# A change to a kernel

A Trainium2 kernel in raw Bass. Each change is traced through the code before it is run; then its result is given, and at the end why.

## The inputs

From the reference program:

~~~python
D_MODEL = 1024
BATCH = 1
SEQ = 256
DEPTH = 1
NSA_HEADS = 8
NSA_KV_GROUPS = 2
NSA_GROUP = NSA_HEADS // NSA_KV_GROUPS
NSA_HEAD_DIM = 64
ROPE_DIM = NSA_HEAD_DIM // 4
ROPE_THETA = 500000.0
CMP_BLOCK = 32
CMP_STRIDE = 16
CMP_HIDDEN = 256
SLC_BLOCK = 64
SLC_TOPK = 16
WINDOW = 512
Q_BLOCK = 128
RET_HEADS = 4
RET_QK_DIM = 128
RET_V_DIM = 256
RET_CHUNK = 128
RET_ROPE_THETA = 10000.0
D_FF = 2816
CONV_WIDTH = 3
EPS = 1e-6
NEG = -1e30
NSA_Q_W = NSA_HEADS * NSA_HEAD_DIM
NSA_KV_W = NSA_KV_GROUPS * NSA_HEAD_DIM
RET_QK_W = RET_HEADS * RET_QK_DIM
RET_V_W = RET_HEADS * RET_V_DIM
IN_SPLITS = (NSA_Q_W, 6 * NSA_KV_W, 3 * NSA_HEADS, RET_QK_W, RET_QK_W, RET_V_W, RET_V_W, 2 * D_MODEL)
IN_PROJ_W = sum(IN_SPLITS)
DEPTH_2 = 2
N_HEADS_A = 8
D_COMP_A = 32
D_V_A = 2 * D_COMP_A
WIDTH_A = N_HEADS_A * D_V_A
ROPE_DIMS = D_COMP_A // 4
WIDTH_B = 512
CONV_WIDTH_2 = 31
N_GROUPS_C = 4
GROUP_C = 128
WIDTH_C = N_GROUPS_C * GROUP_C
N_BRANCH = 3
def setup_inputs(seed=0):
    out = dict(first_inputs(seed))
    for name, value in second_inputs(seed + 1).items():
        if name != "x":
            out[name + "_2"] = value
    return out
def setup_inputs(seed=0):
    import zlib
    import numpy as np
    out = dict(_drawn_inputs(seed))
    spreads = {}
    factors = {'cmp_pe_k': 8.0,
     'cmp_pe_v': 8.0,
     'ret_gn_w': 6.322,
     'norm_ffn_w': 2.777,
     'ffn_conv_b': 4.691,
     'qnorm_g_2': 5.899,
     'knorm_g_2': 6.627,
     'lambda_q1_2': 8.0,
     'lambda_q2_2': 5.48,
     'subln_g_2': 6.386,
     'conv_b_2': 3.434,
     'conv_ln_g_2': 5.611,
     'conv_ln_b_2': 6.351,
     'b_gate_2': 8.0,
     'norm2_g_2': 3.185}
    for name, (base, spread) in spreads.items():
        noise = np.random.default_rng([zlib.crc32(name.encode()), seed]).standard_normal(out[name].shape)
        drawn = base * np.exp(spread * noise) if base else spread * noise
        out[name] = jnp.asarray(drawn.astype(out[name].dtype))
    for name, factor in factors.items():
        out[name] = (out[name] * factor).astype(out[name].dtype)
    return out
~~~

## The kernel

This version passes the check below. Parts that the changes do not touch are left out, as marked.

~~~python
import math
from contextlib import ExitStack
import numpy as np
import concourse.bass as bass
from concourse import mybir
F32 = mybir.dt.float32
R32 = mybir.dt.float32r
BF16 = mybir.dt.bfloat16
ALU = mybir.AluOpType
ACT = mybir.ActivationFunctionType
AXX = mybir.AxisListType.X
D = 1024
S = 256
EPS = 1e-6
NEG = -1e30
FF = 2816
NFT = FF // 128
CW = 2048
NRAW, NHI, AHEAD = 6, 4, 3
# ... lines 20 to 95 left out
    def wait_ge(self, sem, value):
        if self.passed.get(sem, 0) < value:
            self.passed[sem] = value
            self.op.wait_ge(SEM.get(sem), value)
# ... lines 100 to 103 left out
    def at(self, sem, *names, by=1):
        self.now[sem] += by
        self.name(sem, *names)
        return SEM.get(sem), by
# ... lines 108 to 111 left out
    def on(self, *name):
        return ("d_out", 0) if self.known is None else self.known[name]
# ... lines 114 to 123 left out
        before, self.holds[b], self.of[name] = self.holds[b], name, b
# ... lines 125 to 147 left out
def half(n):
    return slice(n * 512, n * 512 + 512)
def tok(tt):
    return slice(tt * 128, tt * 128 + 128)
# ... lines 152 to 159 left out
        for tt in range(2):
# ... lines 161 to 163 left out
    for tt in range(2):
# ... lines 165 to 170 left out
def held_steps(u, late):
    c = UNITS[u]
    yield "split", c[1], 0, 0, 0
    for n in range(16):
        tt, kg = n // 8, n % 8
# ... lines 176 to 178 left out
        yield "mul", c[kg // 4], kg % 4, kg, tt
        if n == 11 and late:
            yield "split", c[1] + AHEAD, 0, 0, 0
        if kg == 7:
            yield "out", c[1], 0, 0, tt
PLAN, UNITS = chunk_plan()
POOL_LO = {i for l in range(2) for u in (*(f"g{l}_{f}" for f in GATES[1:]), f"pc{l}_0", f"pc{l}_1") for i in UNITS[u]}
POOL_LO |= {UNITS[f"{w}{l}"][1] for w in "kq" for l in range(2)}
POOL_LO |= {i for f in range(3, NFT, 2) for i in UNITS[f"up0_{f}"]}
def width(i):
    return PLAN[i][4] * len(PLAN[i][2])
class Tiles:
    pass
def place(nc, ctx):
    t = Tiles()
    base = 16640
    def at(name, kb, shape, dt=F32):
        n = int(np.prod(shape[1:])) * (2 if dt == BF16 else 4)
        assert base + int(kb * 1024) + n <= 229344, name
        return nc.alloc_sbuf_tensor_at(name, shape, dt, offset=base + int(kb * 1024))
    t.raw = [at(f"raw{i}", 8 * i, [128, CW]) for i in range(NRAW)]
# ... lines 200 to 207 stand in the diff
    t.idb = at("idb", p0, [128, 128], BF16)
    t.mkb = at("mkb", p0 + 0.25, [128, 128], BF16)
    t.st = at("st", p0 + 0.5, [128, 512])
    p = p0 + 2.5
    assert p <= 119, p
    t.xn = [at(f"xn{i}", p + 74 + 4 * i, [128, D]) for i in range(2)]
    t.oah = at("oah", p, [128, 4, S], R32)
    t.oal = at("oal", p + 4, [128, 4, S], R32)
    n0 = p + 8
    t.qkv = [at(f"qkv{i}", n0 + 5.25 * i, [128, 1304]) for i in range(2)]
    t.qT = at("qT", n0 + 10.5, [128, 4, S])
    t.kT = at("kT", n0 + 30.5, [128, 2, 2, S])
    t.Ex = [at(f"Ex{i}", (n0 + 16.5, n0 + 18.5, n0 + 80)[i], [128, 2, S]) for i in range(3)]
# ... lines 221 to 224 left out
    t.Swh = at("Swh", n0 + 16.5, [128, 36, 32], R32)
    t.Swl = at("Swl", n0 + 21, [128, 36, 32], R32)
# ... lines 227 to 251 left out
    t.orh = at("orh", n0 + 16, [128, 8, S], R32)
    t.orl = at("orl", n0 + 24, [128, 8, S], R32)
    t.orr = [at(f"orr{i}", n0 + 32 + 4 * i, [128, D]) for i in range(2)]
    t.mh = [at("mh", r0, [128, 8, S], R32)]
    t.ml = [at("ml", r0 + 8, [128, 8, S], R32)]
    t.mg = [at("mg", r0 + 16, [128, 8, S])]
    t.ghi = at("ghi", p, [128, NFT, S], R32)
    t.glo = at("glo", p + 22, [128, NFT, S], R32)
# ... lines 260 to 265 left out
    t.ath, t.atl, t.cvh, t.cvl, t.frh, t.frl = (
        at(n, p + 4 * j, [128, 4, S], R32) for j, n in enumerate(("ath", "atl", "cvh", "cvl", "frh", "frl")))
    t.gm2 = at("gm2", p + 24, [128, 24, S])
    z = p + 48
    t.kh, t.kl = (at(n, z + a, [128, 4, S], R32) for n, a in (("kh", 0), ("kl", 4)))
    t.kst = at("kst", p, [128, 4, 4, S], R32)
    t.qst = at("qst", p + 24, [128, 8, 2, S], R32)
# ... lines 273 to 277 left out
    t.qh, t.ql = (at(n, y + a, [128, 4, S], R32) for n, a in (("qh", 6), ("ql", 20)))
# ... lines 279 to 288 left out
    t.mh.append(at("mh2", z, [128, 8, S], R32))
    t.ml.append(at("ml2", z + 8, [128, 8, S], R32))
    t.mg.append(at("mg2", z + 16, [128, 8, S]))
    t.osq = at("osq", y, [128, D])
    t.psum = ctx.enter_context(nc.psum_tensor("ps", [128, 8, 512], F32))
    t.ps = [t.psum[:, i, :] for i in range(8)]
    t.pb, t.sc, t.tp, t.ob = t.ps[0:4], t.ps[4:6], t.ps[6], t.ps[7]
# ... lines 296 to 299 left out
def weights(i, tile):
    kk = PLAN[i][4]
    return tile[:, 0:width(i)].rearrange("p (k n) -> p k n", k=kk)
# ... lines 303 to 305 left out
def sp_program(sp, t, ev, d):
    at, on = ev.at, ev.on
# ... lines 308 to 310 left out
    def load(sem, dst, src, *names):
        sp.op.dma_start(dst, src).then_inc(*at(sem, *names, by=16))
    def load_raw(i):
        if i >= NRAW:
            sp.wait_ge(*on("used", i - NRAW))
        src = d["in_w"][offs[i]:offs[i + 1]].rearrange("(p n) -> p n", p=128)
        if i < 2:
            for k in range(4):
                load(f"d_{('first', 'second')[i]}{k}", t.raw[i][:, half(k)], src[:, half(k)], ("raw", i, k))
            return
        load(f"d_raw{i % NRAW}", t.raw[i % NRAW][:, 0:width(i)], src, ("raw", i))
    def row(i):
        return d["in_rows"][i:i + 1, :].to_broadcast([128, D])
    def stack_k(l):
        for tt in range(2):
            sp.wait_ge(*on("free", ("k", l, "T", tt)))
        sp.wait_ge(*on("k rest zero", l))
        for j in range(4):
            for r, src in enumerate((t.kh, t.kh, t.kl)):
                load("d_k", t.kst[32 * r:32 * r + 32, j, :, :].bitcast(F32), src[32 * j:32 * j + 32, :, :].bitcast(F32),
                     *([("k stack", l)] * (j + r == 5)))
    def stack_q(l):
        for tt in range(2):
            sp.wait_ge(*on("free", ("q", l, "T", tt)))
        for j in range(4):
            for r, src in enumerate((t.qh, t.ql, t.qh)):
                load(f"d_q{j}", t.qst[32 * r:32 * r + 32, j:8:4, :, :].rearrange("p g c s -> p g (c s)").bitcast(F32),
                     src[32 * j:32 * j + 32, :, :].rearrange("p (g c) s -> p g (c s)", g=2).bitcast(F32),
                     *([("q stack", l, j)] * (r == 2)))
    load("d_x0", t.x[:, 0, :], d["in_x"][0:128, :], ("x", "in", 0, 0), ("x", "in", 0, 1))
    load("d_small", t.sm[:, 0:NEARLY], d["in_small"][:, 0:NEARLY], ("small",))
    for i in range(len(PLAN)):
        if i == 1:
            load("d_x1", t.x[:, 1, :], d["in_x"][128:256, :], ("x", "in", 1, 0), ("x", "in", 1, 1))
        if i == 4:
            load("d_gain", t.gain[:, :], row(NORMS["n3"][1]), ("gain", "n3"))
        if i == 3:
            load("d_small2", t.sm[:, NEARLY:NSMALL], d["in_small"][:, NEARLY:NSMALL], ("small2",))
        if i == UNITS["up1_0"][0]:
            sp.wait_ge(*on("xn", "n3", 1, 1))
            load("d_gain", t.gain[:, :], row(NORMS["n5"][1]), ("gain", "n5"))
        if i == 8:
            sp.wait_ge(*on("h", "n0", 1, 1))
            load("d_dec", t.dec[:, :, :], d["in_dec"], ("dec",))
            load("d_ctab", t.ctab[:, :, :], d["in_ctab"], ("ctab",))
        if i == 30:
            sp.wait_ge(*on("nsa ends", "pe"))
            sp.wait_ge(*on("nsa ends", "dve"))
            load("d_gnw", t.gnw[:, :], row(7), ("gnw",))
        if i == 45:
            sp.wait_ge(*on("up starts", 0, "pe"))
            load("d_gf", t.gain_f[:, :], row(2), ("gain", "f3"))
        for l in range(2):
            if i == UNITS[f"xf{l}"][0]:
                sp.wait_ge(*on("q ends", l, "pe"))
                load("d_cs", t.csT[:, :, :], d["in_cs"], ("cs", l))
                load("d_cd", t.cdT[:, :, :], d["in_cd"], ("cd", l))
            if i == UNITS[f"g{l}_{GATES[1]}"][0]:
                stack_k(l)
# ... lines 370 to 379 stand in the diff
    ident = small(t, "ident")
    w2 = [small(t, n).rearrange("p (h d) -> p h d", h=2) for n in ("w2k", "w2v")]
    def take_bank(name):
        b, before = pb.take(name)
        if before:
            pe.wait_ge(*on("free", before))
        return b
    def signalled(ins, names, sem="pe_weights"):
        if names:
            ins.then_inc(*at(sem, *names))
    def mul3(o, sh, sl, mh, ml, start, stop, names=()):
        pe.op.matmul(o, sh, mh, start=start, stop=False, skip_group_check=True)
        pe.op.matmul(o, sh, ml, start=False, stop=False, skip_group_check=True)
        signalled(pe.op.matmul(o, sl, mh, start=False, stop=stop, skip_group_check=True), names)
    def product(o, a, b, start=True, stop=True, names=()):
        signalled(pe.op.matmul(o, a, b, start=start, stop=stop, skip_group_check=True), names, "pe_small")
    def fixed_bank(name, b):
        before = pb.fix(name, b)
# ... lines 398 to 400 left out
    def turned(name, after, src, n, b=None):
# ... lines 402 to 404 left out
        for j in range(n):
            ins = pe.op.transpose(t.ps[b][:, j * 128:j * 128 + 128], src[:, j * 128:j * 128 + 128], ident)
        ins.then_inc(*at("pe_turned", name))
    def rows(u, hi, lo, data=None, walk=None, hooks=None):
        b = {}
        for what, i, k, kg, tt in walk or rows_steps(u):
            if what == "at" and i in (hooks or {}):
                hooks[i]()
            if what == "mul":
                pe.wait_ge(*on("lo", i, k) if i < 2 else on("lo", i))
                if data:
                    pe.wait_ge(*on(*data(kg, tt)))
                if kg == 0:
                    b[tt] = take_bank((u, tt))
                n = len(PLAN[i][2])
                wh, wl = weights(i, t.whi[i % NHI]), weights(i, t.wlo[i % NRAW])
                ends = [("got", u, tt)] if kg == 7 else []
                if tt == 1 and k == 3:
                    ends.append(("used", i))
                mul3(t.pb[b[tt]][:, 0:n], hi[:, kg, tok(tt)], lo[:, kg, tok(tt)], wh[:, k, :], wl[:, k, :],
                     kg == 0, kg == 7, ends)
            elif what == "step":
                yield
    def feats(u, hi, lo, nk, data=None):
        i = UNITS[u][0]
        wh, wl = weights(i, t.whi[i % NHI]), weights(i, t.wlo[i % NRAW])
        pe.wait_ge(*on("lo", i))
        pairs = len(PLAN[i][2]) // 256
        for p in range(pairs):
            for k in range(nk):
# ... lines 435 to 439 left out
                for f in range(2):
                    o = t.pb[b][:, f * S:f * S + S]
                    c = p * 256 + f * 128
                    first, last = k == 0 and f == 0, k == nk - 1
                    pe.op.matmul(o, wh[:, k, c:c + 128], hi[:, k, :], start=first, stop=False, skip_group_check=True)
                    pe.op.matmul(o, wh[:, k, c:c + 128], lo[:, k, :], start=False, stop=False, skip_group_check=True)
                    ins = pe.op.matmul(o, wl[:, k, c:c + 128], hi[:, k, :], start=False, stop=last,
                                       skip_group_check=True)
                if last:
                    ins.then_inc(*at("pe_weights", ("got", u, p), *([("used", i)] if p == pairs - 1 else [])))
                yield
    def wide_feats(u, b, data):
        i = UNITS[u][0]
        wh, wl = weights(i, t.whi[i % NHI]), weights(i, t.wlo[i % NRAW])
        pe.wait_ge(*on("lo", i))
        for f in range(2):
            fixed_bank((u, f), b + f)
        for k in range(8):
            for w in data(k):
# ... lines 459 to 465 stand in the diff
                ins.then_inc(*at("pe_weights", ("got", u, 0), ("used", i)))
            yield
    def norm_turned(norm, tt, halves=(0, 1)):
        for h in halves:
            turned(("xT", norm, tt, h), [("xn", norm, tt, h)], t.xn[tt][:, half(h)], 4,
                   None if norm == "n0" else 4 + 2 * tt + h)
    def heads_turned(name, src, nblk, after, banks=None):
        for tt in range(2):
            for g in range(nblk // 4):
                turned((name, tt, g), [after(tt)], src[tt][:, half(g)], 4, banks and banks[tt])
    def x_turned(norm, tt, h):
        for k, n, b in late_groups(tt, h):
            turned(("xT", norm, tt, k), [("x", NORMS[norm][0], tt, h)], t.x[:, tt, k * 128:(k + n) * 128], n, b)
    def late_row(norm):
        for tt in range(2):
            pe.wait_ge(*on("rs wide", norm, tt))
        b = fixed_bank(("rsT", norm), 5)
        for tt in range(2):
            ins = pe.op.transpose(t.ps[b][:, tok(tt)], t.xn[tt][:, 0:128], ident)
# ... lines 485 to 488 left out
    for _ in range(52):
        pe.op.matmul(t.ob[:, 0:128], t.zero[:, :], t.zero[:, :], start=True, stop=True, skip_group_check=True)
    pe.wait_ge(*on("small"))
    norm_turned("n0", 0)
    h = t.hhi, t.hlo
# ... lines 494 to 498 left out
    for tt in range(2):
# ... lines 500 to 511 left out
    for tt in range(2):
# ... lines 513 to 516 left out
    for kv, u in enumerate(("cmpk", "cmpv")):
        for w in (("Sw split",), ("Swl ident",)):
            pe.wait_ge(*on(*w))
        for c, i in enumerate(UNITS[u]):
            wh, wl = weights(i, t.whi[i % NHI]), weights(i, t.wlo[i % NRAW])
            pe.wait_ge(*on("lo", i))
            for j in range(8):
                jj = slice((kv * 16 + c * 8 + j) * 32, (kv * 16 + c * 8 + j) * 32 + 128)
                sh, sl = (s_[:, :, :].rearrange("p j c -> p (j c)")[:, jj] for s_ in (t.Swh, t.Swl))
                ends = [("used", i)] if j == 7 else []
                if c == 1 and j == 7:
                    ends.append(("got", u))
                mul3(t.sc[kv][:, 0:256], sh, sl, wh[:, j, :], wl[:, j, :], c == 0 and j == 0, c == 1 and j == 7, ends)
            if kv != c:
                ret_turned("qr", kv)
    for tt in range(2):
# ... lines 533 to 541 left out
    for j in range(4):
        ins = pe.op.transpose(t.ps[b][:, j * 32:j * 32 + 30], t.Hs[0:30, j * 128:j * 128 + 128], ident[0:30, 0:30])
# ... lines 544 to 547 left out
    for gr in range(2):
        for hf in range(2):
            product(t.sc[1][gr * 64:gr * 64 + 64, 0:15], w2[0][:, hf, :], t.Hg[:, 0, hf, gr * 15:gr * 15 + 15],
                    hf == 0, hf == 1, [("kc",)] * (gr + hf == 2))
    steps(g, 1)
    pe.wait_ge(*on("Hr"))
    for hf in range(2):
# ... lines 555 to 577 left out
        tt, hd = units[u]
# ... lines 579 to 600 left out
        tt, hd = units[u]
# ... lines 602 to 613 left out
        for tt in range(2):
# ... lines 615 to 632 left out
    def retention():
        for hd in range(6):
# ... lines 635 to 657 left out
            if hd == 0:
                heads_turned("oaT", t.oa, 4, lambda tt: ("oa", tt))
                ev.name("pe_turned", ("nsa ends", "pe"))
# ... lines 661 to 665 left out
    ev.name("pe_turned", ("ret ends", "pe"))
# ... lines 667 to 670 left out
    def part_of(us, hi, lo, data):
        chunks = UNITS[us[0]] + UNITS[us[1]]
        banks = {}
        def part(n, ks, tt):
            i = chunks[n]
            wh, wl = weights(i, t.whi[i % NHI]), weights(i, t.wlo[i % NRAW])
            group = us[n // 2], tt
            for k in ks:
                kg = n % 2 * 4 + k
                pe.wait_ge(*on("lo", i))
                pe.wait_ge(*on(*data(kg, tt)))
                if kg == 0:
                    banks[group] = take_bank(group)
                ends = [("got", *group)] if kg == 7 else []
                if tt and k == 3:
                    ends.append(("used", i))
                mul3(t.ps[banks[group]][:, :], hi[:, kg, tok(tt)], lo[:, kg, tok(tt)], wh[:, k, :], wl[:, k, :],
                     kg == 0, kg == 7, ends)
        return part
    def to_x(u, m, norm):
        part = part_of(sum_units(u), t.mh[m], t.ml[m], lambda kg, tt: ("mixed", u, kg // 2 * 2))
# ... lines 692 to 694 left out
        for tt in range(2):
# ... lines 696 to 704 left out
    def ffn(n, norm, after):
        ev.name("pe_turned", ("up starts", n, "pe"))
        for f in range(NFT):
# ... lines 708 to 717 left out
        def down(i, k, kg, tt, hf, ends=()):
            pe.wait_ge(*on("lo", i))
            pe.wait_ge(*on("g", n, kg))
            wh, wl = weights(i, t.whi[i % NHI]), weights(i, t.wlo[i % NRAW])
            if kg == 0:
                banks[tt, hf] = fixed_bank((f"dn{n}", tt, hf), 4 + 2 * tt + hf)
            ends = list(ends) + ([("got", f"dn{n}", tt, hf)] if kg == NFT - 1 else [])
            mul3(t.ps[banks[tt, hf]][:, :], t.ghi[:, kg, tok(tt)], t.glo[:, kg, tok(tt)], wh[:, k, half(hf)],
                 wl[:, k, half(hf)], kg == 0, kg == NFT - 1, ends)
        chunks = UNITS[f"dn{n}"]
        def part(c, k, tt, hf):
            i = chunks[c]
            down(i, k, 2 * c + k, tt, hf, [("used", i)] if k + tt + hf == 3 else [])
        held = 3 if after else 2
        for c in range(len(chunks) - held):
            for k in range(2):
                for tt in range(2):
                    for hf in range(2):
                        part(c, k, tt, hf)
        last = [(c, k) for c in range(len(chunks) - held, len(chunks)) for k in range(2)]
        if after:
            for tt in range(2):
                for c, k in last:
                    if tt and (c, k) == last[-1 if after == "n3" else -2]:
                        norm_turned(after, 0)
                    for hf in range(2):
                        part(c, k, tt, hf)
            return
        for tt in range(2):
            for hf in range(2):
                for c, k in last:
                    part(c, k, tt, hf)
    ffn(0, "n1", "n3")
    def layer(l, norm):
        def qk_turned(w):
            for tt in range(2):
                turned((w, l, "T", tt), [(w, l, "roped", tt)], t.qn[2 * (w == "k") + tt][:, :], 4,
                       4 + tt + 2 * (w == "k"))
        part = part_of((f"k{l}", f"q{l}"), *h, lambda kg, tt: ("h", norm, tt, kg // 4))
        part(0, range(4), 0)
        part(1, range(4), 0)
        early = 3 if norm == "n3" else 2
        part(2, range(early), 0)
        norm_turned(norm, 1, (0,))
        part(2, range(early, 4), 0)
        part(0, range(2), 1)
        norm_turned(norm, 1, (1,))
        part(0, range(2, 4), 1)
        for n, tt in ((1, 1), (2, 1), (3, 0), (3, 1)):
            part(n, range(4), tt)
        ev.name("pe_weights", ("q ends", l, "pe"))
# ... lines 769 to 797 left out
        def attention():
            yield
            for u in range(20):
# ... lines 801 to 810 left out
                if u >= 4 and u % 2 == 0:
# ... lines 812 to 817 left out
                    for tt in range(2):
                        for k in range(2):
                            product(t.ob[:, (tt * 4 + hd % 4) * 64:(tt * 4 + hd % 4) * 64 + 64],
                                    t.WT[hd % 2][:, k, tok(tt)], t.v2[k][:, hd * 64:hd * 64 + 64], k == 0, k == 1,
                                    [("pv2", l, hd)] * (tt + k == 2))
                if u < 16:
# ... lines 824 to 828 left out
                    for c in range(2):
                        product(t.sc[u % 2][:, c * S:c * S + S], t.qst[:, hd, c, tok(tt)],
# ... lines 831 to 864 left out
def act_program(act, t, ev, pb):
    at, on = ev.at, ev.on
    st = t.st
    def bank(name):
        return t.ps[pb.find(name)]
    upto = [0]
    def first_splits(i, *ks):
        for k in ks:
            act.wait_ge(*on("raw", i, k))
            act.op.activation(t.whi[i][:, half(k)], t.raw[i][:, half(k)], ACT.Copy).then_inc(
                *at("act_hi", ("hi", i, k), *([("hi", i)] if k == 3 else [])))
        upto[0] = i + 1
    def splits(last):
        while upto[0] <= min(last, len(PLAN) - 1):
# ... lines 879 to 881 left out
            if i >= NHI:
                act.wait_ge(*on("used", i - NHI))
            n = width(i)
            act.op.activation(t.whi[i % NHI][:, 0:n], t.raw[i % NRAW][:, 0:n], ACT.Copy).then_inc(
                *at("act_hi", ("hi", i)))
    def rows(u, out=None):
        for what, i, _, _, tt in rows_steps(u):
# ... lines 889 to 895 left out
        for what, i, _, _, tt in held_steps(u, late):
# ... lines 897 to 910 left out
    def copied(name, dst, src, got=None, scale=1.0):
        act.wait_ge(*on(*(got or name)))
# ... lines 913 to 926 left out
    def norm_squares(norm, tt, after=(), halves=(0, 1)):
# ... lines 928 to 969 left out
    def late_row(norm):
        name = ("rsT", norm)
        act.wait_ge(*on(*name))
        act.op.activation(t.rs[:, :], bank(name)[:, 0:S], ACT.Copy).then_inc(
            *at("act_out", ("rs row", norm), ("free", name)))
    def heads_upper(name, nblk, dst):
        for tt in range(2):
# ... lines 977 to 1001 left out
    for tt in range(2):
# ... lines 1003 to 1006 left out
    for kv, u in enumerate(("cmpk", "cmpv")):
# ... lines 1008 to 1011 left out
        act.wait_ge(*on("got", u))
# ... lines 1013 to 1025 left out
        tt, hd = units[u]
# ... lines 1027 to 1044 left out
        for tt in range(2):
# ... lines 1046 to 1059 left out
    def gate_out(f, after=()):
# ... lines 1061 to 1067 left out
        both = copied_rows(u, dst, 1.0, after)
# ... lines 1069 to 1100 left out
    def to_x(u, norm, after):
        chunks = [i for v in sum_units(u) for i in UNITS[v]]
# ... lines 1103 to 1116 left out
    def ffn(n, norm, after):
# ... lines 1118 to 1125 left out
        def out(f):
# ... lines 1127 to 1137 left out
            ps = bank((f"up{n}_{f}", 0))[:, :].rearrange("p (f s) -> p f s", f=2)
# ... lines 1139 to 1142 left out
        def second_sums(f):
            act.wait_ge(*on("got", f"up{n}_{f}", 0))
# ... lines 1145 to 1154 left out
        chunks = UNITS[f"dn{n}"]
# ... lines 1156 to 1175 left out
    def layer(l, norm):
# ... lines 1177 to 1179 left out
        def glu_out(f):
            act.wait_ge(*on("got", f"glu{l}_{f}", 0))
            act.wait_ge(*on(*(("free", (f"glu{l}_{f - 1}", 0)) if f else ("square sums", l, "q", 1))))
            act.op.activation(t.sq[:, 0:S], bank((f"glu{l}_{f}", 0))[:, S:2 * S], ACT.Sigmoid).then_inc(
                *at("act_out", ("glu", l, f)))
        def qk_out(w, tt):
            act.wait_ge(*on("got", f"{w}{l}", tt))
            if (w, tt) != ("k", 0):
                act.wait_ge(*on("square sums", l, *((w, 0) if tt else ("k", 1))))
            act.op.activation(t.sq[:, :], bank((f"{w}{l}", tt))[:, :], ACT.Square).then_inc(
# ... lines 1190 to 1203 left out
        for tt in range(2):
# ... lines 1205 to 1216 left out
        def gate_out(f):
            def out(p):
                name = (f"g{l}_{f}", 0)
                act.wait_ge(*on("got", *name))
# ... lines 1221 to 1301 left out
def pool_program(pool, t, ev, pb):
    at, on = ev.at, ev.on
# ... lines 1304 to 1323 left out
    def split(i):
        pool.wait_ge(*on("raw", i))
        pool.wait_ge(*on("hi", i))
        for k in range(4):
            pool.op.tensor_tensor(t.wlo[i % NRAW][:, half(k)], t.raw[i % NRAW][:, half(k)],
                                  t.whi[i % NHI][:, half(k)].bitcast(F32), ALU.subtract).then_inc(
                *at("pool_lo", *([("lo", i)] if k == 3 else [])))
    for tt in range(2):
# ... lines 1332 to 1337 left out
    for w in ("qr", "kr"):
        for tt in range(2):
            a = t.ra[2 * (w == "kr") + tt]
            pool.wait_ge(*on("free", (w, tt)))
            pool.op.tensor_tensor(a[:, :], a[:, :], t.rb[tt][:, :], ALU.add).then_inc(
# ... lines 1343 to 1345 left out
    for tt in range(2):
# ... lines 1347 to 1350 left out
    for tt in range(2):
# ... lines 1352 to 1356 left out
    def normed_and_roped(l, w, tt):
# ... lines 1358 to 1374 left out
        pool.op.tensor_tensor(v, a, b, ALU.add).then_inc(*at("pool_small", (w, l, "roped", tt)))
    def layer(l, norm, norm_before_ffn):
# ... lines 1377 to 1380 left out
        pool.wait_ge(*on("got", f"dn{l}", 1, 1))
# ... lines 1382 to 1395 left out
        for b in "ab":
            pool.wait_ge(*ev.mine("pool_small"))
            for f in range(2):
                for p in range(2):
# ... lines 1400 to 1402 left out
                    pool.op.tensor_tensor(m, m, g, ALU.add).then_inc(
                        *at("pool_small", *([("merged", f"out{l}", j)] * (b == "b"))))
        for tt in range(2):
# ... lines 1406 to 1409 left out
def dve_program(dve, t, ev, pb):
    at, on = ev.at, ev.on
    st = t.st
    upto = [0]
    def bank(name):
        return t.ps[pb.find(name)]
# ... lines 1416 to 1438 left out
        for what, i, _, _, tt in rows_steps(u):
# ... lines 1440 to 1446 left out
        for what, i, _, _, tt in held_steps(u, late):
# ... lines 1448 to 1465 left out
    def lower(names, dst, src, hi, after, sem="dve_out"):
        dve.wait_ge(*on(*after))
        dve.op.tensor_tensor(dst, src, hi.bitcast(F32), ALU.subtract).then_inc(*at(sem, *names))
    def copied(names, dst, src, *after):
        for w in after:
            dve.wait_ge(*on(*w))
        dve.op.tensor_copy(dst, src).then_inc(*at("dve_out", *names))
# ... lines 1473 to 1477 left out
    def norm_mean(norm, tt):
        dve.wait_ge(*on("squares", norm, tt))
        dve.op.tensor_scalar(st[:, 4 + tt:5 + tt], st[:, 2 * tt:2 * tt + 1], st[:, 2 * tt + 1:2 * tt + 2], EPS,
                             ALU.add, ALU.add).then_inc(*at("dve_small", ("mean", norm, tt)))
    def norm_scaled(norm, tt):
        dst, rs = t.xn[tt], st[:, 6 + tt:7 + tt]
        dve.wait_ge(*on("rs", norm, tt))
        if norm == "n0":
            for h in range(2):
                dve.op.tensor_scalar(dst[:, half(h)], t.x[:, tt, half(h)], rs, None, ALU.mult).then_inc(
# ... lines 1488 to 1496 left out
    def gained(tt, h):
        await_own("dve_out")
        dve.wait_ge(*on("gain", "f3"))
        dve.op.tensor_tensor(t.xn[tt][:, half(h)], t.x[:, tt, half(h)], t.gain_f[:, half(h)], ALU.mult).then_inc(
            *at("dve_small", ("gained", tt, h)))
    def start_mean(norm, tt):
# ... lines 1503 to 1507 left out
        dve.op.tensor_scalar(a, st[:, 2 * tt:2 * tt + 1], st[:, 2 * tt + 1:2 * tt + 2], EPS, ALU.add, ALU.add).then_inc(
            *at("dve_small"))
        dve.op.tensor_scalar(b, st[:, 16 + 2 * tt:17 + 2 * tt], st[:, 17 + 2 * tt:18 + 2 * tt], None, ALU.add).then_inc(
            *at("dve_small"))
        await_own()
        dve.op.scalar_tensor_tensor(b, a, EPS, b, ALU.mult, ALU.add).then_inc(*at("dve_small", ("mean", norm, tt)))
    def first_result(tt):
        for h in range(2):
            xs = t.x[:, tt, half(h)]
# ... lines 1517 to 1547 left out
        for tt in range(2):
# ... lines 1549 to 1552 left out
        for tt in range(2):
# ... lines 1554 to 1568 left out
    def rope(v, tables, tmp1, tmp2, shape, name):
# ... lines 1570 to 1577 left out
        dve.op.tensor_tensor(v, tmp1, tmp2, ALU.add).then_inc(*at("dve_small", name))
# ... lines 1579 to 1601 left out
    for kv in range(2):
        for hf in range(2):
            pe = small(t, "pe").rearrange("p (v j) -> p v j", v=2)[:, kv, hf * 8:hf * 8 + 8]
            dve.op.tensor_tensor(t.Sw[:, kv, hf * 8:hf * 8 + 8, 0:30].rearrange("p j (g c) -> p j g c", g=2),
                                 x2[:, kv, :, hf * 8:hf * 8 + 120].rearrange("p g (c j) -> p j g c", j=8),
                                 pe.unsqueeze(2).unsqueeze(3).to_broadcast([128, 8, 2, 15]), ALU.add).then_inc(
# ... lines 1608 to 1611 left out
    def rotated(w):
        def out(tt):
            a, b = (m[:, :].rearrange("p (h d) -> p h d", h=4) for m in (t.ra[2 * (w == "kr") + tt], t.rb[tt]))
            ps = bank((w, tt))[:, :].rearrange("p (h d) -> p h d", h=4)
            dve.wait_ge(*on("got", w, tt))
# ... lines 1617 to 1619 left out
            dve.op.tensor_tensor(a, ps, bc(t.ctab[:, tt, 0:128], [128, 4, 128], 1), ALU.mult).then_inc(*at("dve_out"))
            dve.op.tensor_tensor(b[:, :, 0:64], ps[:, :, 64:128], bc(t.ctab[:, tt, 128:192], [128, 4, 64], 1),
                                 ALU.mult).then_inc(*at("dve_out"))
            dve.op.tensor_tensor(b[:, :, 64:128], ps[:, :, 0:64], bc(t.ctab[:, tt, 192:256], [128, 4, 64], 1),
                                 ALU.mult).then_inc(*at("dve_out", ("free", (w, tt))))
# ... lines 1625 to 1629 left out
    for tt in range(2):
# ... lines 1631 to 1637 left out
    await_own("dve_out")
    for hf in range(2):
        dve.op.tensor_copy(t.Hr[:, hf, :].rearrange("p (g r c) -> p g r c", g=2, r=4),
                           bc(t.Hg[:, 1, hf, 0:30].rearrange("p (g c) -> p g c", g=2), [128, 2, 4, 15], 2)).then_inc(
# ... lines 1642 to 1647 left out
    dve.op.tensor_tensor(t.VC[0:120, :, :], bc(t.tp[0:120, 0:64], [120, 8, 64], 1),
                         bc(small(t, "bm")[0:120, :], [120, 8, 64], 2), ALU.mult).then_inc(*at("dve_out", ("VC",)))
# ... lines 1650 to 1655 left out
    def compressed(tt):
# ... lines 1657 to 1659 left out
        for gr in range(2):
            dve.op.tensor_tensor(t.cs[:, gr * 4:gr * 4 + 4, :],
                                 t.sc[0][:, 0:128].rearrange("p (b g c) -> p b g c", g=2, c=16)[:, :, gr, 0:15],
                                 bc(madd, [128, 4, 15], 1), ALU.add).then_inc(
# ... lines 1664 to 1671 left out
        dve.op.tensor_reduce(l, t.cs[:, :, :], AXX, ALU.add).then_inc(*at("dve_small"))
# ... lines 1673 to 1688 left out
        dve.op.tensor_tensor(t.oa[tt][:, :].rearrange("p (h d) -> p h d", h=8),
                             t.ob[:, :].rearrange("p (h d) -> p h d", h=8), bc(r, [128, 8, 64], 2),
                             ALU.mult).then_inc(*at("dve_out", ("oa cmp", tt)))
    def score_max(u):
        tt, hd = units[u]
# ... lines 1694 to 1703 left out
    def values(u):
        tt, hd = units[u]
# ... lines 1706 to 1718 left out
        await_own("dve_out")
        dve.op.tensor_tensor(dst, dst, four[:, :, 0, :], ALU.add).then_inc(*at("dve_small"))
        await_own()
        dve.op.tensor_tensor(dst, dst, four[:, :, 1, :], ALU.add).then_inc(
# ... lines 1723 to 1725 left out
        for tt in range(2):
# ... lines 1727 to 1747 left out
    ev.name("dve_out", ("nsa ends", "dve"))
    mv = st[:, 128:144].rearrange("p (h t c) -> p h t c", h=4, t=2)
    bn = st[:, 144:192].rearrange("p (h t c) -> p h t c", h=4, t=2)
    def retention():
        for hd in range(6):
            k = hd - 1
            b = (t.tp, t.ob)[k % 2]
            if 0 <= k < 4:
# ... lines 1756 to 1761 left out
                dve.op.tensor_scalar(st[:, 192 + 2 * k:194 + 2 * k], mv[:, k, :, 1], 1.0, EPS, ALU.mult,
                                     ALU.add).then_inc(*at("dve_small", ("ret var", k)))
            if hd < 4:
# ... lines 1765 to 1768 left out
                dve.op.tensor_tensor(t.STt[hd % 2][:, :], t.sc[hd % 2][:, 0:384], t.dec[:, hd, :], ALU.mult).then_inc(
                    *at("dve_out", ("STt", hd)))
            yield
            if 0 <= k < 4:
                dve.wait_ge(*on("ret rs", k))
                for tt in range(2):
                    dve.op.tensor_scalar(t.orr[tt][:, k * 256:k * 256 + 256], b[:, tt * 256:tt * 256 + 256],
                                         mv[:, k, tt, 0:1], st[:, 200 + 2 * k + tt:201 + 2 * k + tt], ALU.subtract,
                                         ALU.mult).then_inc(*at("dve_out", *([("orr", k)] * tt)))
            yield
        for tt in range(2):
            dve.wait_ge(*on("sg gained", tt))
            await_own("dve_out")
# ... lines 1782 to 1786 left out
    def ya_out(f):
        def out(p):
            j = 4 * f + 2 * p
            name = (f"ya{f}", p)
            dve.wait_ge(*on("got", *name))
            dve.wait_ge(*on("gm sigmoid", f))
            dve.op.tensor_tensor(t.mg[0][:, j:j + 2, :], pair(name), t.gm[j // 2], ALU.mult).then_inc(
                *at("dve_out", ("ya gated", j // 2), ("free", name)))
        return out
    def mixed_lower(u, j, m):
        jj = slice(j, j + 2)
        lower([("mixed", u, j)], t.ml[m][:, jj, :], t.mg[m][:, jj, :], t.mh[m][:, jj, :],
              ("mixed hi", u, j))
    def yb_out(f):
        def out(p):
            name = (f"yb{f}", 0)
            dve.wait_ge(*on("got", *name))
            dve.wait_ge(*on("gm sigmoid", 2))
            dve.op.tensor_tensor(t.gm[4 + f], pair(name), t.gm[4 + f], ALU.mult).then_inc(
                *at("dve_out", ("free", name)))
            m = t.mg[0][:, 2 * f:2 * f + 2, :]
            await_own("dve_out")
            dve.op.tensor_tensor(m, m, t.gm[4 + f], ALU.add).then_inc(*at("dve_small", ("merged", "mo", 2 * f)))
            mixed_lower("mo", 2 * f, 0)
        return out
    for f in range(2):
# ... lines 1813 to 1818 stand in the diff
        dve.op.tensor_tensor(xs, bank(group)[:, :], xs, ALU.add).then_inc(
            *at("dve_out", ("x", stage, tt, h), ("free", group)))
    def to_x(u, norm):
        us = sum_units(u)
        chunks = UNITS[us[0]] + UNITS[us[1]]
        def add(tt, h):
            add_to_x(u, tt, h, (us[h], tt), ("got", us[h], tt))
        for n in range(2):
            splits(chunks[n] + AHEAD)
        add(0, 0)
        add(1, 0)
        late_lower(norm, 0, 0)
        late_lower(norm, 1, 0)
        add(0, 1)
        splits(chunks[2] + AHEAD)
        norm_mean(norm, 0)
        late_lower(norm, 0, 1)
        add(1, 1)
        late_lower(norm, 1, 1)
        splits(chunks[3] + AHEAD)
        late_wide(norm)
    to_x("mo", "n1")
    fc = small(t, "fconv").rearrange("p (f v c) -> p f v c", f=NFT, v=2)
    def ffn(n, norm, after):
        def g_lower(f):
            lower([("g", n, f)], t.glo[:, f, :], t.fg[f % 2][:, :], t.ghi[:, f, :], ("g hi", n, f), "dve_small")
        def convolved(f):
            name = (f"up0_{f}", 0)
            u, ps = t.fu[f % 2], pair(name)
            dve.wait_ge(*on("fu biased", f))
            for j in (1, 2):
                for v in range(2):
                    ends = [("fu", 0, f), ("free", name)] if j + v == 3 else []
                    dve.op.scalar_tensor_tensor(u[:, v, j:S], ps[:, v, 0:S - j], fc[:, f, v, 2 - j:3 - j], u[:, v, j:S],
                                                ALU.mult, ALU.add).then_inc(*at("dve_out", *ends))
                await_own("dve_out") if j == 1 else None
        def scaled(f):
            name = (f"up{n}_{f}", 0)
            rows_of = bc(t.rs[:, :], [128, 2, S], 1)
            if n:
                u = t.fu[f % 2][:, :, :]
                dve.wait_ge(*on("second sums", n, f))
                dve.op.tensor_tensor(u, t.psum[:, f % 2 * 2:f % 2 * 2 + 2, 0:S], u, ALU.add).then_inc(
                    *at("dve_out", *[("free", (name[0], v)) for v in range(2)]))
                await_own("dve_out")
                dve.wait_ge(*on("rs row", norm))
                dve.op.tensor_tensor(u, u, rows_of, ALU.mult).then_inc(*at("dve_out", ("scaled", n, f)))
                return
            dve.wait_ge(*on("got", *name))
            dve.wait_ge(*on("rs row", norm))
            dve.op.tensor_tensor(pair(name), pair(name), rows_of, ALU.mult).then_inc(
                *at("dve_out", ("scaled", n, f)))
        def gated(f):
# ... lines 1872 to 1874 left out
            dve.op.tensor_tensor(t.fg[f % 2][:, :], t.fu[f % 2][:, 1, :], t.fs[f % 2][:, :], ALU.mult).then_inc(
                *at("dve_out", ("fg", n, f)))
        def up_out(f):
            if n == 0 and 0 <= f - 1 < NFT:
                convolved(f - 1)
            late = 1 if n else 2
            if 0 <= f - late < NFT:
                gated(f - late)
            if 0 <= f - late - 1 < NFT:
                g_lower(f - late - 1)
            if f < NFT:
                scaled(f)
        for f in range(NFT):
            run(feats(f"up{n}_{f}", 8, lambda p: up_out(f)))
        chunks = UNITS[f"dn{n}"]
        splits(chunks[0] + AHEAD)
        for f in range(NFT, NFT + (2 if n else 3)):
            up_out(f)
        for i in chunks[1:-2]:
            splits(i + AHEAD)
        down_added(n, after, 0)
        if after:
            start_mean(after, 0)
            norm_scaled(after, 0)
            norm_lower(after, 0)
# ... lines 1900 to 1905 stand in the diff
                gained(tt, hf)
    ffn(0, "n1", "n3")
    def layer(l, norm):
        li = 0.8 - 0.6 * math.exp(-0.3 * l)
        (k0, k1), (q0, q1) = UNITS[f"k{l}"], UNITS[f"q{l}"]
        if norm == "n3":
            splits(q0)
            start_mean(norm, 1)
        else:
            start_mean(norm, 1)
            splits(q0)
        norm_scaled(norm, 1)
        norm_lower(norm, 1)
# ... lines 1919 to 1923 left out
        dve.op.tensor_reduce(nl[:, 0:2], lp, AXX, ALU.add).then_inc(*at("dve_small", ("lambda sums", l)))
        def glu_out(f):
# ... lines 1926 to 1928 left out
            dve.op.tensor_tensor(t.gp[:, f, 15:15 + S], pair(name)[:, 0, :], t.sq[:, 0:S], ALU.mult).then_inc(
                *at("dve_out", ("free", name)))
# ... lines 1931 to 1934 left out
        def conv_some(n):
            for f, j in todo[:n]:
                acc = t.pb[3][:, (f % 2) * S:(f % 2) * S + S]
                if (f, j) == (0, 0):
                    dve.wait_ge(*on("free", pb.find(("conv", l))))
                    await_own("dve_out")
# ... lines 1941 to 1944 left out
                if j == 0:
                    ins = dve.op.tensor_scalar(acc, t.gp[:, f, 0:S], cw[:, f, 0:1], cvec[:, 0, f:f + 1],
                                               ALU.mult, ALU.add)
                else:
                    ins = dve.op.scalar_tensor_tensor(t.cv[:, f, :] if j == 30 else acc, t.gp[:, f, j:j + S],
                                                      cw[:, f, j:j + 1], acc, ALU.mult, ALU.add)
# ... lines 1951 to 1953 left out
        def qk_out(w, tt):
# ... lines 1955 to 1959 left out
            dve.op.tensor_tensor(g16(t.qn[n][:, :]), g16(bank((f"{w}{l}", tt))[:, :]), bc(gain, [128, 16, 32], 1),
                                 ALU.mult).then_inc(*at("dve_out", ("free", (f"{w}{l}", tt))))
            dve.op.tensor_reduce(ss, g16(t.sq[:, :]), AXX, ALU.add).then_inc(
# ... lines 1963 to 1965 left out
            dve.op.tensor_scalar(ss, ss, k, EPS * 32 * k, ALU.mult, ALU.add).then_inc(
                *at("dve_small", ("qk mean", l, w, tt)))
        def qk_lower(w):
            for tt in range(2):
                name = (w, l, "T", tt)
                hi, lo = (t.qh, t.ql) if w == "q" else (t.kh, t.kl)
                lower([("free", name)], lo[:, :, tok(tt)], bank(name)[:, :].rearrange("p (k s) -> p k s", k=4),
                      hi[:, :, tok(tt)], ("T hi", w, l, tt))
        qk_out("k", 0)
        dve.wait_ge(*on("lambda exp", l))
        dve.op.scalar_tensor_tensor(nl[:, 2:3], nl[:, 1:2], -li, nl[:, 0:1], ALU.add, ALU.subtract).then_inc(
# ... lines 1977 to 1980 left out
        for tt in range(2):
# ... lines 1982 to 2007 left out
        def combine(u):
# ... lines 2009 to 2019 left out
            dve.op.scalar_tensor_tensor(t.W2[u % 2][:, :], t.sc[u % 2][:, S:2 * S], cc[:, hd, tt:tt + 1],
                                        t.E2[u % 2][:, :], ALU.mult, ALU.add).then_inc(*at("dve_out", ("W2", l, u)))
# ... lines 2022 to 2043 left out
        def after_attention():
# ... lines 2045 to 2051 left out
            dve.op.scalar_tensor_tensor(t.cv[:, :, :], bc(t.sc[0][:, 0:S], [128, 4, S], 1), -1.0 / 512, t.cv[:, :, :],
                                        ALU.mult, ALU.add).then_inc(*at("dve_small", ("cv centred", l)))
            dve.wait_ge(*on("o2 sq", l))
            dve.op.tensor_reduce(ss, t.osq[:, :].rearrange("p (g d) -> p g d", d=64), AXX, ALU.add).then_inc(
                *at("dve_small"))
            await_own()
            dve.op.tensor_scalar(ss, ss, 1.0 / 64 / z, EPS / z, ALU.mult, ALU.add).then_inc(
# ... lines 2059 to 2066 left out
            dve.op.tensor_scalar(st[:, 272:274], t.sc[1][:, 0:2], 1.0 / 512, EPS, ALU.mult, ALU.add).then_inc(
# ... lines 2068 to 2080 left out
        def branch_out(n, f):
            def out(p):
# ... lines 2083 to 2085 left out
                dve.wait_ge(*on("got", *name))
# ... lines 2087 to 2131 left out
def _small(a):
# ... lines 2133 to 2146 left out
    def rope(dim, theta):
        half = dim // 2
# ... lines 2149 to 2204 left out
~~~

## The check

Each version is built for the chip and then run in the instruction-level simulator with its race detector on. The run must end, and the outputs must be finite and agree with the reference within bounds. A version can fail by a data race, a semaphore race, a deadlock, NaN or inf, wrong values, a read of memory that it has not written, or a refusal by the build. The simulator fills memory that was never written with NaN and refuses most reads of bytes that still belong to an earlier tile.

## Change 1, to the kernel above

~~~diff
--- before.py
+++ after.py
@@ -200,8 +200,8 @@
     t.wlo = [at(f"wlo{i}", 8 * i, [128, CW], R32) for i in range(NRAW)]
     t.whi = [at(f"whi{i}", 48 + 8 * i, [128, CW], R32) for i in range(NHI)]
     t.x = at("x", 80, [128, 2, D])
-    t.hh = at("hh", 88, [128, 8, 2, S], R32)
-    t.hhi, t.hlo = t.hh[:, :, 0, :], t.hh[:, :, 1, :]
+    t.hh = at("hh", 88, [128, 8, 2 * S], R32)
+    t.hhi, t.hlo = t.hh[:, :, 0:S], t.hh[:, :, S:2 * S]
     t.gain = at("gain", 104, [128, D])
     t.sm = at("sm", 108, [128, NSMALL])
     p0 = 108 + (NSMALL * 4 + 1023) // 1024
@@ -370,10 +370,13 @@
             if i == UNITS[f"g{l}_{GATES[3]}"][0]:
                 stack_q(l)
         load_raw(i)
-    for tt in range(2):
-        for h in range(2):
-            sp.wait_ge(*on("x", "dn2", tt, h))
-        load("d_out", d["out"][tok(tt), :], t.x[:, tt, :])
+    for tt, h in ((0, 0), (0, 1), (1, 0)):
+        sp.wait_ge(*on("x", "dn2", tt, h))
+        load("d_out", d["out"][tok(tt), half(h)], t.x[:, tt, half(h)])
+    for piece in range(2):
+        sp.wait_ge(*on("x", "dn2", 1, 1, piece))
+        col = slice(512 + 256 * piece, 768 + 256 * piece)
+        load("d_out", d["out"][tok(1), col], t.x[:, 1, col])
     sp.wait_ge(*ev.mine("d_out"))
 def pe_program(pe, t, ev, pb):
     at, on = ev.at, ev.on
@@ -459,7 +462,7 @@
                 pe.wait_ge(*on(*w))
             for f in range(2):
                 o, c = t.ps[b + f], slice(f * 128, f * 128 + 128)
-                pe.op.matmul(o[:, :], wh[:, k, c], t.hh[:, k, :, :], start=k == 0, stop=False, skip_group_check=True)
+                pe.op.matmul(o[:, :], wh[:, k, c], t.hh[:, k, :], start=k == 0, stop=False, skip_group_check=True)
                 ins = pe.op.matmul(o[:, 0:S], wl[:, k, c], t.hhi[:, k, :], start=False, stop=k == 7,
                                    skip_group_check=True)
             if k == 7:
@@ -1813,6 +1816,12 @@
         run(feats(f"ya{f}", 4, ya_out(f)))
     for f in range(4):
         run(feats(f"yb{f}", 8, yb_out(f)))
+    def last_sum(n):
+        dve.wait_ge(*on("got", f"dn{n}", 1, 1))
+        for piece in range(2):
+            xs = t.x[:, 1, 512 + 256 * piece:768 + 256 * piece]
+            dve.op.tensor_tensor(xs, bank((f"dn{n}", 1, 1))[:, 256 * piece:256 * piece + 256], xs, ALU.add).then_inc(
+                *at("dve_out", ("x", f"dn{n}", 1, 1, piece)))
     def add_to_x(stage, tt, h, group, got):
         dve.wait_ge(*on(*got))
         xs = t.x[:, tt, half(h)]
@@ -1900,6 +1909,9 @@
         down_added(n, after, 1)
     def down_added(n, after, tt):
         for hf in range(2):
+            if tt and hf and not after:
+                last_sum(n)
+                return
             group = (f"dn{n}", tt, hf)
             add_to_x(f"dn{n}", tt, hf, group, ("got", *group))
             if after == "n3":
~~~

### Trace

1. The diff, hunk by hunk.
- `place`: `t.hh` goes from `[128, 8, 2, S]` to `[128, 8, 2 * S]` at the same offset 88, and `t.hhi`, `t.hlo` become column slices of it.
- `sp_program`: the two output stores become five, with waits on `("x","dn2",0,0)`, `(0,1)`, `(1,0)` and on two new names `("x","dn2",1,1,piece)`. All five increment `d_out`.
- `wide_feats`: the moving operand `t.hh[:, k, :, :]` becomes `t.hh[:, k, :]`.
- `dve_program`: the new `last_sum(n)` adds the bank of `("dn{n}",1,1)` into `t.x[:, 1, 512:1024]` in two pieces of 256 columns.
- `down_added`: at `tt=1, hf=1` with no `after`, it calls `last_sum(n)` and returns.

2. The layout of `hh`. Before, element (k, j, s) lay at k*512 + j*256 + s. Now `t.hh[:, :, 0:S]` puts hhi (k, s) at k*512 + s, and `t.hh[:, :, S:2 * S]` puts hlo (k, s) at k*512 + 256 + s. Every address is unchanged. The size is 8*512*4 = 16384 bytes, from 88 KiB to 104 KiB, where `t.gain` starts, as before. Both views still have shape [128, 8, 256], so `hi[:, kg, tok(tt)]` in `rows` and `hi[:, k, :]` in `feats` index as before. For kg = 7, tt = 1 the read of hhi covers elements 3584+128 to 3584+255, inside the tensor. The only printed use of the full `t.hh` is the changed one in `wide_feats`; the marker says that left-out parts are untouched by the change.

3. The matmul in `wide_feats`. Does `t.hh[:, k, :]` cover the intended columns? For k = 0 it is elements 0 to 511, hi then lo; for k = 3, 1536 to 2047; for k = 7, 3584 to 4095. The output `o[:, :]` is 512 fp32 columns, one full bank, and the moving operand is [128, 512], which the Trainium skill gives as the maximum. The following `o[:, 0:S]` with `t.hhi[:, k, :]` adds wl times hi into the first half. Accumulation starts at `start=k == 0` over the whole bank and is not altered. The operand is the same contiguous run with one dimension fewer. Dtype R32 is kept on both sides.

4. Which call reaches `last_sum`? `ffn(0, "n1", "n3")` has a true `after`. The name `dn2` in the SP program, and the Pool lines waiting on `f"dn{l}"` for each layer's start, place dn0 before layer 0, dn1 before layer 1 and dn2 at the end. The calls for n = 1 and 2 are in left-out lines. The pre-change SP code read x after `dn2` as the result, so dn2 is the final stage and the only one for which no later norm is needed; PE's `if after:` branch and its fallthrough, which runs tt then hf then the last chunks, fit that. If n = 1 has its following norm as `after`, its path is untouched.

5. The trips of `down_added(2, None, tt)`. tt = 0, hf = 0 and 1: `tt and hf` is false, so `add_to_x` publishes `("x","dn2",0,0)` and `(0,1)`. tt = 1, hf = 0: false again, so `("x","dn2",1,0)`. tt = 1, hf = 1: `last_sum(2)`, then `return`, which is the last trip. The skipped text after it includes `if after == "n3":`, false here. Scope: `last_sum` stands in `dve_program` beside `add_to_x`, and `bank` and `dve` are there.

6. The new DVE instructions. `dve.wait_ge(*on("got", f"dn{n}", 1, 1))` is the name PE publishes with `("got", f"dn{n}", tt, hf)` at `kg == NFT - 1`; its increment is attached to the last matmul of that group. The bank is number 4 + 2 + 1 = 7, under the key `("dn2", 1, 1)` that PE's `fixed_bank` uses. Piece 0: PSUM columns 0 to 255 into x columns 512 to 767. Piece 1: PSUM 256 to 511 into x 768 to 1023. One PSUM input, one SBUF input and an SBUF output, all from partition 0 and fp32, which VectorE may take. In-place on exactly equal ranges is what `add_to_x` already has for the half. Does piece 1 need piece 0's result? The ranges are disjoint in x and in PSUM, so no wait is needed between them.

7. The removed names. `last_sum` does not publish `("x","dn2",1,1)` or `("free", ("dn2",1,1))`. Is either still awaited? The SP loop now waits on the five-part names instead. The free name would matter to a later taker of bank 7; dn2 is the last product, with nothing after it to take the bank. ACT's use of x after a down stage is for the next norm, and for the last stage there is none; those ACT lines are left out.

8. The new SP waits. `sp.wait_ge(*on("x","dn2",1,1,piece))` looks up exactly the tuple that `*at("dve_out", ("x", f"dn{n}", 1, 1, piece))` publishes. The value of piece 1 is one above piece 0's on `dve_out`, and in `wait_ge` a larger value does emit a wait. The increments come from one in-order engine, each attached to the add itself. With no known table yet, `on` returns `("d_out", 0)`, so a first pass needs no name.

9. The stores against the adds. Could a store read columns still being added? Store (1,0) reads x[:, 1, 0:512] while DVE may write 512 to 1023: disjoint bytes. Store piece 0 reads 512 to 767 after its own wait, while piece 1 writes 768 to 1023. Stores for tt = 0 wait on both halves separately. The output columns are 0:512 and 512:1024 for the first 128 rows, then 0:512, 512:768, 768:1024: each element once, with no overlap.

10. The semaphore `d_out`. Five stores in flight share it, and the Trainium skill warns that early engine completions of a later DMA can fill the count for an earlier one. The only wait on it is `sp.wait_ge(*ev.mine("d_out"))` after all five, at 5*16 = 80, which is the full total; no increment remains that could stand in for another. No intermediate value is awaited.

11. Deadlock. SP waits in the order DVE publishes: (0,0), (0,1), (1,0), piece 0, piece 1. For these adds DVE waits on PE only, and nothing printed waits on `d_out` except the last line. All weight loads are issued before these waits, as before.

12. Weighing. No printed line yields a fault: the addresses of `hh` are identical, and each output column has one add and one later store. The riskiest new access is the store of columns 512:768 while DVE adds the next piece, closed by `sp.wait_ge(*on("x", "dn2", 1, 1, piece))` and the disjoint slices. What remains is a left-out reader of the dropped names or of the four-dimensional `hh`, which no printed line shows. The forecast is that the version passes.

Verdict before the run: it passes the check (chance of passing: 92 in 100).

### Result

The version passed the check.

## Why change 1 passed

A near version failed with a data race:

~~~text
PsumBankConflict: PSUM bank conflict (core 0): DVE READ(ps) and the earlier PE WRITE(ps) both use PSUM bank 7, partitions 0-31, and nothing orders them: the earlier instruction is PE instruction #7976 and engine DVE is only synchronized with PE instructions through #7964.
Prior Instruction I-8812 :  PE Matmult out=[dt.float32@ps_set+3840:[[4096, 128], [1, 256]]] in=[dt.float32r@whi2_63_set+1792:[[2048, 128], [1, 256]], dt.float32r@glo_127_set+5504:[[5632, 128], [1, 128]]] start_tensor_calc=False stop_tensor_calc=True tile_size=(128, 128) tile_position=(0, 0)  update:S[pe_weights]++1
[cut]
~~~

From that version to this one:

~~~diff
--- before.py
+++ after.py
@@ -748,15 +748,7 @@
             return
         for tt in range(2):
-            for hf in range(2 - tt):
+            for hf in range(2):
                 for c, k in last:
                     part(c, k, tt, hf)
-        for piece in range(2):
-            for c, k in last:
-                i, kg = chunks[c], 2 * c + k
-                wh, wl = weights(i, t.whi[i % NHI]), weights(i, t.wlo[i % NRAW])
-                col = slice(512 + 256 * piece, 768 + 256 * piece)
-                ends = [("got", f"dn{n}", 1, 1, piece)] if kg == NFT - 1 else []
-                mul3(t.ps[7][:, 256 * piece:256 * piece + 256], t.ghi[:, kg, tok(1)], t.glo[:, kg, tok(1)],
-                     wh[:, k, col], wl[:, k, col], False, kg == NFT - 1, ends)
     ffn(0, "n1", "n3")
     def layer(l, norm):
@@ -1826,8 +1818,8 @@
         run(feats(f"yb{f}", 8, yb_out(f)))
     def last_sum(n):
+        dve.wait_ge(*on("got", f"dn{n}", 1, 1))
         for piece in range(2):
-            dve.wait_ge(*on("got", f"dn{n}", 1, 1, piece))
             xs = t.x[:, 1, 512 + 256 * piece:768 + 256 * piece]
-            dve.op.tensor_tensor(xs, t.ps[7][:, 256 * piece:256 * piece + 256], xs, ALU.add).then_inc(
+            dve.op.tensor_tensor(xs, bank((f"dn{n}", 1, 1))[:, 256 * piece:256 * piece + 256], xs, ALU.add).then_inc(
                 *at("dve_out", ("x", f"dn{n}", 1, 1, piece)))
     def add_to_x(stage, tt, h, group, got):
~~~

The fragile place is bank 7, which PE fills for `("dn2", 1, 1)` and `last_sum` reads in two pieces. The line that keeps it right is `dve.wait_ge(*on("got", f"dn{n}", 1, 1))`, placed before the piece loop. PE attaches that name to the last matmul of the whole 512-column group (`kg == NFT - 1`), so PE has finished the group before DVE reads either piece.

The near version split the group on PE and waited per piece inside the loop. Its message names a DVE read of bank 7 and a PE write at offset 3840 = 7*512 + 256, the columns of piece 1. The glo offset 5504 = 21*256 + 128 gives kg = 21. So #7976 is the closing matmul of piece 1. One piece is 4 (c, k) pairs of 3 matmuls, 12 in all, and 7976 - 7964 = 12: DVE knew only that piece 0 had ended, so the read is piece 0's: piece 1's read would have waited for #7976 itself.

Disjoint columns did not help. The deciding rule, in the message and in the Trainium skill's PSUM page, is that two engines must be ordered per bank and 32-partition quadrant, whatever the columns.

The `hh` reshape leaves every address unchanged. Each store waits for the add of its own columns.

The trace in hindsight. The forecast was right. Step 6 decided it: it quotes the wait on the whole group and ties its increment to the last matmul. Between the two pieces it compared only byte ranges, though, and it did not name the bank rule that makes the whole-group wait necessary. Step 12 chose the store of columns 512:768 as the riskiest access; the near run points to the PSUM read instead.

Steps 4 and 7 rested on left-out lines for the calls of `ffn` with n = 1 and 2 and for readers of the dropped names; the pass settles that doubt for the simulator. A run on the chip: not run.

To carry over. When a PSUM drain is split into column pieces, check that the reader waits for the writer's last matmul into that bank and quadrant, not merely the last one into the columns read, or that the writer's later matmuls into that bank and quadrant wait for the read.
